# A change to a kernel

A Trainium2 kernel in raw Bass. Each change is traced through the code before it is run; then its result is given, and at the end why.

## The inputs

From the reference program:

~~~python
D_MODEL = 1024
BATCH = 1
SEQ = 512
DEPTH = 1
MEM_LEN = 256
RMS_EPS = 1e-6
RW_HEADS = 8
RW_HEAD_DIM = 64
RW_WIDTH = RW_HEADS * RW_HEAD_DIM
DECAY_LORA = 64
AAA_LORA = 64
LNX_EPS = 64e-5
L2_EPS = 1e-12
SW_HEADS = 8
SW_KV_HEADS = 2
SW_GROUP = SW_HEADS // SW_KV_HEADS
SW_HEAD_DIM = 64
SW_WIDTH = SW_HEADS * SW_HEAD_DIM
SW_KV_WIDTH = SW_KV_HEADS * SW_HEAD_DIM
WINDOW = 128
BLOCK = 128
ROPE_THETA = 10000.0
NEG_INF = -1e30
X_HEADS = 4
X_HEAD_DIM = 128
X_WIDTH = X_HEADS * X_HEAD_DIM
N_BRANCHES = 3
IN_SPLITS = (RW_WIDTH, RW_WIDTH, RW_WIDTH, DECAY_LORA, AAA_LORA, RW_WIDTH,
             SW_WIDTH, SW_KV_WIDTH, SW_KV_WIDTH, SW_WIDTH,
             X_WIDTH, X_WIDTH,
             N_BRANCHES * D_MODEL)
IN_WIDTH = sum(IN_SPLITS)
N_MEM = 256
A_HEADS = 8
HEAD_DIM = 64
A_WIDTH = A_HEADS * HEAD_DIM
IDX_HEADS = 4
IDX_DIM = 64
TOPK_MAX = 256
Q_BLOCK = 128
B_GROUPS = 8
B_WIDTH = D_MODEL - A_WIDTH
CONV_B_WIDTH = 31
MIX_WIDTH = A_WIDTH + B_WIDTH
D_FF = 2816
def setup_inputs(seed=0):
    out = dict(first_inputs(seed))
    for name, value in second_inputs(seed + 1).items():
        if name != "x":
            out[name + "_2"] = value
    return out
def setup_inputs(seed=0):
    import zlib
    import numpy as np
    out = dict(_drawn_inputs(seed))
    spreads = {}
    factors = {'mem_norm_g': 8.0,
     'w2': 3.443,
     'a0': 2.819,
     'k_k': 3.345,
     'lnx_g': 2.698,
     'lnx_b': 8.0,
     'q_norm_g': 8.0,
     'k_norm_g': 8.0,
     'sinks': 8.0,
     'xq_norm_g': 8.0,
     'xk_norm_g': 8.0,
     'norm_mix_g_2': 3.431,
     'conv_b_b_2': 3.574,
     'ln_b_g_2': 5.698,
     'ln_b_b_2': 7.142,
     'norm_cross_g_2': 8.0,
     'norm_mem_g_2': 8.0,
     'norm_ffn_g_2': 3.988,
     'ffn_conv_b_2': 6.032,
     'norm_final_g_2': 2.952}
    for name, (base, spread) in spreads.items():
        noise = np.random.default_rng([zlib.crc32(name.encode()), seed]).standard_normal(out[name].shape)
        drawn = base * np.exp(spread * noise) if base else spread * noise
        out[name] = __import__('jax').numpy.asarray(drawn.astype(out[name].dtype))
    for name, factor in factors.items():
        out[name] = (out[name] * factor).astype(out[name].dtype)
    return out
~~~

## The kernel

This version passes the check below. Parts that the changes do not touch are left out, as marked.

~~~python
import math
from contextlib import ExitStack
import numpy as np
import concourse.bass as bass
from concourse import mybir
P = 128
T = 512
NT = T // P
D = 1024
KD = D // P
M = 256
HD = 64
C = 64
# ... lines 14 to 73 left out
    after = np.where(col > row, MASKED, 0.0)
# ... lines 75 to 80 left out
        self.sem, self.n = sem, 0
    def inc(self, ins):
        ins.then_inc(self.sem, 1)
        self.n += 1
def build(nc, xt, memt, mem2t, weights, cols_d, cst_d, wa2_d, pos_d, pos2_d, out_d):
# ... lines 86 to 90 left out
    ADD, SUB, MUL, MAX, MIN = ALU.add, ALU.subtract, ALU.mult, ALU.max, ALU.min
    with ExitStack() as ctx:
        def sb(name, shape, dt=f32):
            return ctx.enter_context(nc.sbuf_tensor(name, shape, dt))
        def signal(name):
            return Signal(ctx.enter_context(nc.semaphore(name)))
# ... lines 97 to 107 left out
        arena = sb("arena", [P, ARENA])
# ... lines 109 to 121 left out
        kk, bb = take(4, T), take(4, T)
# ... lines 123 to 141 left out
        bT, kT, vT = take(T), take(T), take(T)
        aT = take(8, P)
        RB = take(8, P)
        RK = tmp[:, 1:4:2, :]
        AK = take(8, C)
        WU = take(8, P)
        pair_of_chunks = WU.rearrange("p a b -> p (a b)")
        AB, XX = (pair_of_chunks[:, i * 8 * C:(i + 1) * 8 * C].rearrange("p (a b) -> p a b", a=8) for i in range(2))
        XT, YT = take(8, C), take(8, C)
        ML = take(2, 8, C)
# ... lines 152 to 166 left out
        vwi = take(NT, 68)
# ... lines 168 to 199 left out
        def set_sums(name, n):
            if name == "front sets":
                at = (v, r)[n % 2]
            elif name == "gates":
                at = gate_sums
            elif name == "gates a":
                at = (bb, kk)[n % 2]
            else:
                at = wsum8[:, n % 2]
            return [at[:, i, :] for i in range(4)]
        bank = [ctx.enter_context(nc.psum_tensor(f"bank{i}", [P, T], f32)) for i in range(2)]
# ... lines 211 to 213 left out
        bank += [vpair[:, 0, :], vpair[:, 1, :], apair[:, 0, :], apair[:, 1, :], opair[:, 0, :], opair[:, 1, :]]
        def col(name, i=0, n=1, of=cols):
            o, m = COLS[name]
            assert i + n <= m
            return of[:, o + i:o + i + n]
        def con(name, i=0, n=P):
            o, m = CST[name]
            return cst[:, o + i * n:o + (i + 1) * n]
        def tok(t, n=P):
            return slice(t * n, (t + 1) * n)
        panel_in = [signal(f"panel_in{s}") for s in range(RING)]
        x_in = [signal(f"x_in{i}") for i in range(4)]
        cst_in, cols_in, wa2_in, pos_in, pos2_in, mem_in, mem2_in, out_done = (signal(n) for n in (
            "cst_in", "cols_in", "wa2_in", "pos_in", "pos2_in", "mem_in", "mem2_in", "out_done"))
        dense_done = signal("dense_done")
        dense_act, dense_dve = signal("dense_read_by_act"), signal("dense_read_by_dve")
        v_done, v_read = signal("vbank_done"), signal("vbank_read")
        a_done, a_read = signal("abank_done"), signal("abank_read")
        o_done, o_read = signal("obank_done"), signal("obank_read")
        act_chain, dve_chain, pool_chain = signal("act_chain"), signal("dve_chain"), signal("pool_chain")
        halves, trig_ready = signal("halves"), signal("trig_ready")
        square_ready, total_ready = signal("square_ready"), signal("total_ready")
        sq_ready, rinv_ready, norm_applied = signal("sq_ready"), signal("rinv_ready"), signal("norm_applied")
        raw_ready, raw_used = signal("raw_ready"), signal("raw_used")
        lora_ready, decay_ready, exps_ready, head_done, rk_ready = (signal(n) for n in (
            "lora_ready", "decay_ready", "exps_ready", "head_done", "rk_ready"))
        th_ready, silu_done = signal("th_ready"), signal("silu_done")
        rope_done = signal("rope_done")
# ... lines 242 to 248 stand in the diff
        block1_done, glu_ready, glu_used, u_ready = (signal(n) for n in ("block1_done", "glu_ready", "glu_used", "u_ready"))
        rel_ready, rel_used = signal("rel_ready"), signal("rel_used")
        tap_ready, tap_added, squares_ready = signal("tap_ready"), signal("tap_added"), signal("conv_squares_ready")
        conv_ready, mix_ready, conv_th = signal("conv_ready"), signal("mix_ready"), signal("conv_th")
        ffn_g, ffn_c, ffn_th, ffn_prod = (signal(n) for n in ("ffn_g", "ffn_c", "ffn_th", "ffn_prod"))
        x_final, x_scaled, scale_ready, h_final = (signal(n) for n in ("x_final", "x_scaled_by_pool", "scale_ready", "h_final"))
        part_done, wsum_ready, h_t_ready, prod_t_ready = (signal(n) for n in (
            "part_done", "weight_sums_ready", "h_sums_ready", "prod_sums_ready"))
        operand_ready, sum_done, sum_read, qc_ready = (signal(n) for n in (
            "operand_sums_ready", "square_sum_done", "square_sum_read", "qc_ready"))
        down_used, x_added, p1_copied = signal("down_used"), signal("x_added"), signal("p1_copied")
        mem_early_in = signal("mem_early_in")
        gate_summed, gate_th = signal("gate_summed"), signal("gate_th")
        t_ready, c_read, gates_th = signal("h_operand_sums_ready"), signal("set_c_bank_read"), signal("gates_th")
        p1_sbuf = tmp[:, 2, HT:T]
        den_ready = signal("den_ready")
        sin_ready, decay_th, u_zero = (signal(n) for n in ("sin_ready", "decay_th", "u_zero"))
        ones_in = signal("ones_in")
        h_ready, h_used = signal("h_ready"), signal("h_used")
# ... lines 268 to 281 left out
        GATE_SETS = len(GATES)
        GATE_PAIRS = 7 + 2 + 2
# ... lines 284 to 309 left out
        GATED = [("dve", 4), ("dve", 4), ("dve", 4), ("act", 2), ("dve", 4), ("dve", 4)] * GATE_SETS
# ... lines 311 to 339 left out
        CHUNKS = []
        for j in range(4):
            edges = [0, 2, 4, 6, 8, 10, 11] if j % 2 == 0 else [0, 1, 3, 5, 7, 9, 11]
            for a, b in zip(edges, edges[1:]):
                CHUNKS.append((j, a, b, len(source)))
                for tile in (j, j + 4):
                    for k0 in (a, a + HF):
                        source += range(DOWN0 + FF * tile + k0, DOWN0 + FF * tile + k0 + b - a)
        for first in (GLU - 64, OUT2 + 32, OUT2 + 32 + 64):
            at = source.index(first)
# ... lines 350 to 369 left out
        for m, (_, a, b, at) in enumerate(CHUNKS):
            if (at + 4 * (b - a)) % PB == 0:
                last_user[at // PB] = chunk_end(m)
# ... lines 373 to 375 left out
        def fast_banks(name, n):
            g = start[name]
            return [bank[g % 2], bank[(g + 1) % 2], bank[2], bank[3]] if n % 2 == 0 else bank[4:8]
# ... lines 379 to 386 left out
        def plain_banks(name, n):
            if name == "front sets":
                six = [*bank[0:4], *bank[6:8]]
# ... lines 390 to 392 left out
        def fast_banks_of_gates(n):
            g = start["gates a"] + n
            return (bank[g % 2], bank[6], bank[(g + 1) % 2], bank[7]) if n % 2 == 0 else (bank[2], bank[4], bank[3], bank[5])
        def set_banks(n):
            return bank[4:8] if n % 2 == 0 else bank[0:4]
        def halves_of(a):
            return a[:, 0:HT], a[:, HT:T]
        def window_jobs():
            jobs = []
            for b in range(NT):
                k0 = max(b - 1, 0) * P
                nk = (b + 1) * P - k0
                for kv in range(2):
                    for u_ in range(2):
                        rows, pairs = slice(64 * u_, 64 * u_ + 64), slice(2 * kv, 2 * kv + 2)
                        score = [[(memq[rows, 2 * kv + i, tok(b)], skd[rows, kv, k0:k0 + nk])] for i in range(2)]
                        pv = [(lambda o, rows=rows: o[rows, 0:2 * P],
                               [(sv[:, k0 // P + s, kv * HD:kv * HD + HD], lambda pt, s=s: pt[:, 2 * s * P:2 * (s + 1) * P])
                                for s in range(nk // P)])]
                        mask = con("causal", 1) if b == 0 else con("band", 0, 2 * P)
                        head = COLS["sinks"][0] + 4 * kv + u_
                        jobs.append((nk, HD ** -0.5, score, mask, cols[:, head:head + 3:2], pv,
                                     lambda o, rows=rows: o[rows, 0:2 * P].rearrange("p (i t) -> p i t", i=2),
                                     yb[rows, pairs, tok(b)], yb[rows, pairs, tok(b)]))
            return jobs
        def memory_jobs():
            jobs = []
            for hd in range(4):
                for j in range(2):
                    score = [[(xq[:, hd, tok(2 * j + u_)], km[:, hd, :])] for u_ in range(2)]
                    pv = [(lambda o: o[:, 0:2 * P],
                           [(vm[:, s, tok(hd)], lambda pt, s=s: pt[:, 2 * s * P:2 * (s + 1) * P]) for s in range(2)])]
                    dst = yc[:, hd, tok(j, 2 * P)]
                    jobs.append((M, P ** -0.5, score, None, None, pv, lambda o: o[:, 0:2 * P], dst, dst))
            return jobs
        def sparse_jobs():
            jobs = []
            for b in range(NT):
                nk = (b + 1) * P
                mask = con("causal", 1) if b == 0 else sel[:, b - 1, 0:nk]
                n = 2 if b < 2 else 1
                for p0 in range(0, 4, n):
                    for u_ in range(2):
                        rows, pairs = slice(64 * u_, 64 * u_ + 64), slice(p0, p0 + n)
                        score = [[(q2[rows, p0 + i, tok(b)], kd[rows, 0:nk])] for i in range(n)]
                        pv = [(lambda o, rows=rows, n=n: o[rows, 0:n * P],
                               [(vwi[:, s, 0:HD], lambda pt, s=s, n=n: pt[:, n * s * P:n * (s + 1) * P]) for s in range(nk // P)])]
                        jobs.append((nk, HD ** -0.5, score, mask, None, pv,
                                     lambda o, rows=rows, n=n: o[rows, 0:n * P].rearrange("p (i t) -> p i t", i=n),
                                     mix[rows, pairs, tok(b)], None))
            return jobs
        def cross_jobs():
            jobs = []
            for hd in (0, 2, 1, 3):
                for j in range(2):
                    score = [[(qc[:, 2 * hd + c, tok(2 * j + u_)], k2[:, 2 * hd + c, :]) for c in range(2)] for u_ in range(2)]
                    pv = [(lambda o, c=c: o[:, 2 * c * P:2 * (c + 1) * P],
                           [(v2[:, s, tok(2 * hd + c)], lambda pt, s=s: pt[:, 2 * s * P:2 * (s + 1) * P]) for s in range(2)])
                          for c in range(2)]
                    jobs.append((M, (2 * P) ** -0.5, score, None, None, pv,
                                 lambda o: o[:, :].rearrange("p (c t) -> p c t", c=2),
                                 oc[:, 2 * hd:2 * hd + 2, tok(j, 2 * P)], None))
            return jobs
        def paired_with(j, first):
            return j >= first and (j - first) % 2 == 0
        def scored_in(i, n, first):
            return [j for j in (i,) if j < min(n, first)] + [j for j in (i, i + 1) if paired_with(i, first) and j < n]
        def weighed_in(i, n, first):
            return [j for j in (i - 3,) if 0 <= j < first and j < n] + [
                j for j in (i - 4, i - 3) if paired_with(i - 4, first) and j < n]
        def taken_in(i, n, first):
            return [j for j in (i - 4,) if 0 <= j < first and j < n] + [
                j for j in (i - 5, i - 4) if paired_with(i - 5, first) and j < n]
        LAST_HALVES = [(KD - 2, slice(0, HT)), (KD - 1, slice(HT, T)), (KD - 2, slice(HT, T)), (KD - 1, slice(0, HT))]
        SCALED_BY_POOL = (6, 7)
# ... lines 468 to 474 stand in the diff
        KEYS_AT = (13, 18, 21, 24)
        APPLY_AT = (15, 19, 22, 25)
        MIXED = [(lwa, 12)] + [(k[:, i, :], 4 + i) for i in range(4)] + [
            (dst[:, i, :], m + i) for i in range(4) for dst, m in ((r, 0), (v, 8))]
        SPLIT = 18
        POOL_TAPS = TAPS - 1 + SPLIT - 1
        def even_fills(i):
            return 1, 1, 1
        def sparse_fills(i):
# ... lines 484 to 489 stand in the diff
            mm = nc.tensor.matmul
            bufs = {"att": (SP, PT), "sq": kk, "lo": sq}
            def slot(i):
                return bufs["lo"][:, i, :] if i < 4 else bufs["sq"][:, i - 4, :]
            def mean_square(i):
                return bb[:, i, :] if i < 4 else kk[:, 1, :]
            def rinv_square(i):
                return SP[:, i, :] if i < 4 else PT[:, 0, :]
            state = {"block": 0, "group": 0, "v": 0, "a": 0, "o": 0, "sq": 0, "total": 0, "h": 0}
            def weight():
                b = state["block"]
# ... lines 501 to 505 left out
            def dense_bank():
# ... lines 507 to 510 left out
                return bank[g % 2]
# ... lines 512 to 514 left out
            def dense_pairs(srcs, n=T, every=2):
                o = dense_bank()
                for c, src in enumerate(srcs):
                    last = mm(o[:, 0:n], weight(), src, start=c == 0, stop=c == len(srcs) - 1)
# ... lines 519 to 525 left out
            def dense_normed(order=range(KD)):
                o = dense_bank()
                w = [weight() for _ in range(KD)]
                for n, c in enumerate(order):
                    state["h"] += 1
                    pe.wait_ge(h_ready.sem, state["h"])
                    last = mm(o[:, :], w[c], h[:, c, :], start=n == 0, stop=n == KD - 1)
                end_group(last)
            def fast_sets(name, src, first_half, second_half, after_set={}, split=()):
                for n in range(FAST):
# ... lines 536 to 539 left out
                    def product(o, lhs, rhs):
                        for k in range(4):
                            last = mm(o, lhs(k), rhs(k), start=k == 0, stop=k == 3)
                        return last
                    def summed(i):
                        pe.wait_ge(wsum_ready.sem, 4 * s + i + 1)
                        return lambda k: sums[i][:, tok(k)]
# ... lines 547 to 575 left out
            def plain_set(name, n, at={}):
# ... lines 577 to 580 left out
                def product(o, lhs, rhs):
                    for k in range(4):
                        last = mm(o, lhs(k), rhs(k), start=k == 0, stop=k == 3)
                    return last
                def summed(i):
                    pe.wait_ge(wsum_ready.sem, 4 * s + i + 1)
                    return lambda k: sums[i][:, tok(k)]
# ... lines 588 to 717 left out
            def take_bank(kind):
                b0, done, read = rings[kind]
                n = state[kind]
                state[kind] += 1
                if n >= 2:
                    pe.wait_ge(read.sem, n - 1)
                return bank[b0 + n % 2]
            def take_pair(kind):
                _, _, read = rings[kind]
                n = state[kind]
                state[kind] += 2
                if n:
                    pe.wait_ge(read.sem, n)
                return {"v": vpair, "a": apair, "o": opair}[kind]
# ... lines 732 to 748 left out
            def attention(jobs, work=iter(()), fills=even_fills, inject={}, first=99):
# ... lines 750 to 777 left out
                for i in range(n + 3):
# ... lines 779 to 783 left out
                    if 2 <= i <= n + 1:
# ... lines 785 to 794 left out
                        a_done.inc(last)
# ... lines 796 to 802 left out
            def memory_keys(g):
                o = dense_bank()
                for n in range(2):
                    w = [weight() for _ in range(KD)]
                    for i, c in enumerate(MEM_ORDER):
                        if g == 0 and n == 0:
                            next_h()
                        last = mm(o[:, n * M:(n + 1) * M], w[c], memg[:, c, :], start=i == 0, stop=i == KD - 1)
# ... lines 811 to 817 left out
            single("a", con("ones"), mem_squares[:, MEM_ORDER[0], :], M)
# ... lines 819 to 826 left out
            norm_sums(con("ones"), 2, 1, M)
            fill(work)
            norm_sums(con("ones"), 2, 1, M, first=2)
            fill(work, 4 + 7 + 2)
            norm_sums(con("ones"), 2, 1)
            fill(work)
            norm_sums(con("ones"), 2, 1, first=2)
# ... lines 834 to 838 left out
            norm_sums(con("head_ones"), 2, 1)
            finish(work)
            work = dense_tokens_pairs(h, NT)
            fill(work, 2)
            norm_sums(con("head_ones"), 2, 1, first=2)
            fill(work, 4)
            norm_sums(con("head_ones"), 1, 1, first=4)
# ... lines 846 to 849 left out
            def decay_sums(i):
                pe.wait_ge(lora_ready.sem, 1)
                single("a", wa2[0:64, tok(i)], lwa[0:64, :])
                single("a", wa2[64:128, tok(i)], lwa[64:128, :])
            def bonus_sum(i):
                pe.wait_ge(rk_ready.sem, i + 1)
                single("v", con("head_ones"), E[0])
# ... lines 857 to 863 left out
            inject[KK_AT].append(lambda: norm_sums(con("head_ones"), 4, 1))
# ... lines 865 to 870 left out
            n_ml = 0
            pe.wait_ge(head_done.sem, 4)
            heads = [(2 * i + b, i, 64 * b, 4 * b + i) for i in range(4) for b in range(2)]
            for t in range(NT):
                def gram(o, lhs, rhs):
                    last = [None, None]
                    for hd, i, p0, _ in heads:
                        last[hd % 2] = mm(o[:, hd % 2, tok(i)], lhs[p0:p0 + 64, i, tok(t)], rhs[p0:p0 + 64, i, tok(t)],
                                          start=True, stop=True)
                    return last
                def chunk_gram(o, slot_, lhs, rhs):
                    last = [None, None]
                    for hd, i, p0, _ in heads:
                        at = (4 * slot_ + i) * C
                        for c in range(2):
                            cols_ = tok(2 * t + c, C)
                            last[hd % 2] = mm(o[64 * c:64 * c + 64, hd % 2, at:at + C], lhs[p0:p0 + 64, i, cols_],
                                              rhs[p0:p0 + 64, i, cols_], start=True, stop=True)
                    return last
                def crossed_gram(o, lhs, rhs):
                    for hd, i, p0, _ in heads:
                        if hd % 2:
                            for c in range(2):
                                cols_ = tok(2 * t + c, C)
# ... lines 895 to 917 stand in the diff
                        last = nc.tensor.transpose(o[:, tok(i)], src[:, i, tok(t)], con("ident"))
                    a_done.inc(last)
                o = take_pair("v")
                v_done.inc(chunk_gram(o, 0, bb, kk)[0])
                v_done.inc(crossed_gram(o, bb, kk))
                o = take_pair("o")
                for last in gram(o, bb, r):
                    o_done.inc(last)
                if t == 0:
                    pe.wait_ge(o_read.sem, gates_from)
                fill(work, 4)
                o = take_pair("v")
                chunk_gram(o, 0, kk, bb)
                for last in chunk_gram(o, 1, k, kk):
                    v_done.inc(last)
                transposed(kk)
                transposed(v)
# ... lines 935 to 964 stand in the diff
                            v_done.inc(last)
                fill(work, 4)
# ... lines 967 to 973 stand in the diff
                pe.wait_ge(gram_ready.sem, 3 * t + 3)
                o = take_bank("v")
                for hd, i, p0, at in heads:
                    last = mm(o[p0:p0 + 64, tok(i)], WU[:, at, 0:HD], RB[:, at, :], start=True, stop=True)
                v_done.inc(last)
                o = take_bank("v")
                for hd, i, p0, at in heads:
                    ov = o[p0:p0 + 64, tok(i)]
                    mm(ov, WU[:, at, HD:P], RB[:, at, :], start=True, stop=False)
                    last = mm(ov, vT[:, tok(hd, HD)], RK[:, hd % 2, tok(i)], start=False, stop=True)
                v_done.inc(last)
                pe.wait_ge(tm_ready.sem, 4 * (t + 1))
                o = take_pair("o")
                last = [None, None]
                for i in range(4):
                    for c in range(2):
                        cr = slice(64 * c, 64 * c + 64)
                        for hd, _, p0, at in heads[2 * i:2 * i + 2]:
                            last[c] = mm(o[p0:p0 + 64, c, tok(i, HD)], WU[cr, at, 0:HD], bT[cr, tok(hd, HD)], start=True, stop=True)
                for ins in last:
                    o_done.inc(ins)
                o = take_pair("v")
                for i in range(4):
                    for c in range(2):
                        cr = slice(64 * c, 64 * c + 64)
                        for hd, _, p0, at in heads[2 * i:2 * i + 2]:
                            mm(o[p0:p0 + 64, c, tok(i, HD)], bT[cr, tok(hd, HD)], WU[cr, at, HD:P], start=True, stop=False)
                            last[c] = mm(o[p0:p0 + 64, c, tok(i, HD)], kT[cr, tok(hd, HD)], vT[cr, tok(hd, HD)], start=False, stop=True)
                for ins in last:
                    v_done.inc(ins)
                fill(work, 4 if 0 < t < NT - 1 else 8)
                pe.wait_ge(mn_ready.sem, t + 1)
                if t == NT - 1:
                    finish(work)
                    last_fill = plain_sets("gates a", 4)
                    pe.wait_ge(o_read.sem, state["o"])
                for c in range(2):
# ... lines 1011 to 1017 left out
                    o = take_bank("v")
                    for hd in range(8):
                        i, p0 = hd // 2, 64 * (hd % 2)
                        last = mm(o[p0:p0 + 64, i * C:(i + 1) * C], s[p0:p0 + 64, i * HD:(i + 1) * HD],
                                  r[p0:p0 + 64, i, tok(cc, C)], start=True, stop=True)
                    v_done.inc(last)
                    if cc < 7:
                        o = take_bank("v")
                        for hd in range(8):
                            i, p0 = hd // 2, 64 * (hd % 2)
                            last = mm(o[p0:p0 + 64, i * HD:(i + 1) * HD], MT[p0:p0 + 64, c, i * HD:(i + 1) * HD],
                                      s[p0:p0 + 64, i * HD:(i + 1) * HD], start=True, stop=True)
                        v_done.inc(last)
                    if c == 0 and t < NT - 1:
                        fill(work, 4)
            fill(last_fill)
            for i in range(4):
                pe.wait_ge(lnx_ready.sem, 1)
                single("v", con("head_ones"), rwy[:, i, :])
                fill(last_fill)
            fill(last_fill)
            pe.wait_ge(v_read.sem, state["v"])
            fill(last_fill, 2)
            bufs["lo"] = gn_sq
            norm_sums(con("head_ones"), 2, 1)
            fill(last_fill)
            norm_sums(con("head_ones"), 2, 1, first=2)
            bufs["lo"] = sq
            finish(last_fill)
            for j in range(8):
                if j == 0:
                    pe.wait_ge(norm_applied.sem, 2 + 8 + 5 + 4 + 4)
                if j == 2:
                    state["total"] += 1
                    pe.wait_ge(total_ready.sem, state["total"])
                    single("a", con("ones"), mem2_squares[:, 0, :], M)
# ... lines 1054 to 1057 left out
            pe.wait_ge(v_read.sem, state["v"])
            pe.wait_ge(o_read.sem, state["o"])
# ... lines 1060 to 1062 left out
            dense_tokens(h, NT, 68)
            work = stream([hs] * 12)
            pe.wait_ge(dense_dve.sem, reads("dve", start["index"] + 1))
            for i in range(2):
                single("v", con("rot2"), qi[:, i, :])
            fill(work, 2)
            pe.wait_ge(dense_act.sem, reads("act", start["index"] + 2))
            single("v", con("rot2"), kraw)
# ... lines 1071 to 1107 left out
            pe.wait_ge(o_read.sem, state["o"])
            pe.wait_ge(v_read.sem, state["v"])
# ... lines 1110 to 1144 left out
            fast_stage("cross o", oc, lambda: pe.wait_ge(o_read.sem, state["o"] - 2), lambda: pe.wait_ge(o_read.sem, state["o"]))
# ... lines 1146 to 1219 left out
        def _(act):
# ... lines 1221 to 1231 left out
            def do(ins, sig=act_chain):
                sig.inc(ins)
                act.wait_ge(sig.sem, sig.n)
# ... lines 1235 to 1242 left out
            def a_in():
                st["a"] += 1
                act.wait_ge(a_done.sem, st["a"])
# ... lines 1246 to 1297 left out
            def read_through(reading, stage_, pairs):
                while reading["done"] < through(stage_, pairs):
                    if stage_[reading["done"]][0] == "act":
                        reading["todo"].pop(0)()
                    reading["done"] += 1
            def attention(jobs, stage_=(), todo=(), fills=even_fills, before={}, first=99, outputs=False):
# ... lines 1304 to 1306 left out
                reading = {"done": 0, "todo": list(todo)}
                for i in range(n + 3 if outputs else n + 2):
# ... lines 1309 to 1324 left out
                    if i < n:
# ... lines 1326 to 1331 left out
                        if mask is None:
                            act.wait_ge(v_done.sem, v_of[i] + 1)
# ... lines 1334 to 1340 left out
                    if 2 <= i <= n + 1:
# ... lines 1342 to 1344 left out
                        if outputs and i >= 4:
                            act.wait_ge(o_done.sem, o_base + i - 3 + paired_with(i - 4, first))
                        elif st["pt"] > 2:
                            act.wait_ge(o_done.sem, st["pt"] - 2 + (i >= 4 and paired_with(i - 4, first)))
# ... lines 1349 to 1352 left out
                    for j in taken_in(i + 1, n, first) if outputs else ():
                        view, dst = jobs[j][6:8]
                        st["o"] += 1
                        act.wait_ge(o_done.sem, st["o"] + paired_with(j, first))
                        do_at(fn(dst, view(bank[6 + (st["o"] - 1) % 2]), ACT.Copy), o_read, st["o"])
                read_through(reading, stage_, 4 * len(stage_))
            def a_read_inc(n=1):
                act.sem_inc(a_read.sem, n)
                a_read.n += n
            def a_pair():
                st["a"] += 2
                act.wait_ge(a_done.sem, st["a"])
                return apair
# ... lines 1366 to 1390 left out
            def memory_value(n):
                copy_dense(vm[:, :, tok(n)], dense_in()[:, 0:M].rearrange("p (s d) -> p s d", s=2))
# ... lines 1393 to 1426 left out
            copy_dense(sv, dense_in()[:, :].rearrange("p (s d) -> p s d", s=NT))
# ... lines 1428 to 1436 left out
            def decay_tanh(i):
# ... lines 1438 to 1442 left out
                do(fn(E[0], o[:, :], ACT.Tanh, bias=col("w0", i, of=half), scale=0.5), decay_th)
                a_read_inc()
                o = a_in()
                do(fn(E[5], o[:, :], ACT.Tanh, bias=col("a0", i, of=half), scale=0.5), decay_th)
                a_read_inc()
# ... lines 1448 to 1460 left out
                      [lambda n=n: silu_in(ya[:, n]) for n in range(4)], before=before, first=8)
            act.wait_ge(head_done.sem, 4)
            act.wait_ge(silu_done.sem, 12)
            reading = {"done": 0, "todo": [gate] * GATE_SETS}
            act.wait_ge(o_read.sem, 24)
            for t in range(NT):
                read_through(reading, GATED, 2 * GATE_PAIRS * t)
                if t:
                    act.wait_ge(mn_ready.sem, t)
                o = a_in()
                crossed(aT[:, :, 0:HD], o[:, :].rearrange("p (i b d) -> p i b d", i=4, b=2))
# ... lines 1472 to 1484 stand in the diff
                    read_through(reading, GATED, 2 * (GATE_PAIRS * t + 1 + l))
                o = a_pair()
                do(fn(WU.rearrange("p (b i) d -> p b (i d)", b=2), o[:, :, :], ACT.Copy), wu_ready)
                a_read_inc(2)
                read_through(reading, GATED, 2 * (GATE_PAIRS * t + 7))
            read_through(reading, GATED, GATE_PAIRS * GATE_SETS)
            act.wait_ge(lnx_ready.sem, 5)
            bufs["lo"] = gn_sq
            norms([rwy[:, i, :] for i in range(4)], 1, 1.0 / HD, col("eps_lnx"))
            bufs["lo"] = sq
            for n in range(4):
# ... lines 1496 to 1516 left out
            copy_dense(vwi, dense_in()[:, 0:NT * 68].rearrange("p (t d) -> p t d", t=NT))
# ... lines 1518 to 1521 left out
            def glu_value(i):
                do(fn(ga[:, i % 2], dense_in()[:, :], ACT.Copy), glu_ready)
                dense_act_inc()
            def taps(n):
                while n and st["tap"] < TAPS + SPLIT:
# ... lines 1527 to 1531 left out
                    else:
# ... lines 1533 to 1535 left out
                        do(fn(cprod[:, k % 4], u[:, i, w:w + T], ACT.Copy, scale=weight_), tap_ready)
# ... lines 1537 to 1539 left out
            def relus(t):
                nk = (2 + t) * P
                for hd in range(4):
# ... lines 1543 to 1547 left out
                    a_read_inc()
# ... lines 1549 to 1574 left out
            def conv_tanh():
                for i in range(4):
                    act.wait_ge(conv_ready.sem, 3 + 4 + i + 1)
                    do(fn(tmp[:, i], mix[:, 4 + i, :], ACT.Tanh, bias=col("ln_b_b", i, of=half), scale=col("ln_b_g", i, of=half)), conv_th)
            attention(sparse_jobs(), CROSSKV,
                      [lambda n=n: copy_dense(k2[:, n, :], dense_in()[:, 0:M]) for n in range(7)] +
                      [lambda n=n: copy_dense(v2[:, :, tok(n, M)], dense_in()[:, :].rearrange("p (s d) -> p s d", s=2)) for n in range(4)] +
# ... lines 1582 to 1635 left out
        def _(dve):
# ... lines 1637 to 1646 left out
            def do(ins, sig=dve_chain):
                sig.inc(ins)
                dve.wait_ge(sig.sem, sig.n)
            def signal_now(sig):
                dve.sem_inc(sig.sem, 1)
                sig.n += 1
            def tt(out, a, b, op, sig=dve_chain):
                do(V.tensor_tensor(out, a, b, op), sig)
# ... lines 1655 to 1660 left out
            def copy(out, a, sig=dve_chain):
                do(V.tensor_copy(out, a), sig)
            def v_in(later=0):
                st["v"] += 1
                dve.wait_ge(v_done.sem, st["v"] + later)
# ... lines 1666 to 1671 left out
            def read_through(reading, stage_, pairs):
                while reading["done"] < through(stage_, pairs):
                    f = reading["todo"].pop(0)
                    if f is not None:
                        f()
                    reading["done"] += 1
# ... lines 1678 to 1768 left out
            def attention(jobs, stage_=(), todo=(), fills=even_fills, after={}, first=99, outputs=True, later={}):
                n = len(jobs)
                reading = {"done": 0, "todo": list(todo)}
# ... lines 1772 to 1794 left out
                for i in range(n + 4):
# ... lines 1796 to 1816 left out
                    for j in taken_in(i, n, first):
# ... lines 1818 to 1823 left out
                        dve.wait_ge(o_done.sem, st["o"] + paired_with(j, first))
# ... lines 1825 to 1951 left out
            def decay_sums(i):
# ... lines 1953 to 1956 left out
                do(V.tensor_tensor_scan(E[1], con("restart", 0, T), E[0], 0.0, MUL, ADD))
                sums = E[1].rearrange("p (c t) -> p c t", t=C)
                tt(gexp[:, i, 0:7], sums[:, 0:7, C - 1], sums[:, 0:7, C // 2 - 1], SUB)
                tt(gexp[:, i, 0:7], gexp[:, i, 0:7], sums[:, 1:8, C // 2 - 1], ADD)
                tt(E[2].rearrange("p (c t) -> p c t", t=C), sums, sums[:, :, C // 2 - 1:C // 2].broadcast_to([P, T // C, C]), SUB)
                tt(E[3], E[2], E[0], SUB, decay_ready)
            def decay_keys(i):
# ... lines 1964 to 1969 left out
                tt(bb[:, i, :], kk[:, i, :], E[5], MUL)
            def decay_apply(i):
# ... lines 1972 to 1974 left out
                tt(bb[:, i, :], bb[:, i, :], E[4], MUL)
# ... lines 1976 to 1978 left out
                tt(bonus[:, i, :], o[:, :], v[:, i, :], MUL, v_read)
                signal_now(head_done)
# ... lines 1981 to 1996 left out
            def first_quarter():
                a, b = halves_of(dense_in())
                copy(c21, a)
# ... lines 2000 to 2009 left out
            def last_quarter():
                a, _ = halves_of(dense_in())
                tt(c12, c12, a, ADD, dense_dve)
                signal_now(gate_summed)
# ... lines 2014 to 2021 left out
                stt(tmp[:, 2] if n % 2 else partial[j], gate_out[:, i, :], 1.0, o[:, :], ADD, MUL, dense_dve)
                if n % 2:
                    tt(partial[j], partial[j], tmp[:, 2], ADD)
            reading = {"done": 0, "todo": [f for n in range(GATE_SETS) for f in (
                first_quarter, second_quarter, third_quarter, last_quarter,
                lambda n=n: gated(n, 0), lambda n=n: gated(n, 1))]}
            def v_pair():
                st["v"] += 2
                dve.wait_ge(v_done.sem, st["v"])
                return vpair
            def o_pair():
# ... lines 2033 to 2042 stand in the diff
                return a.rearrange("p (b i) t -> p b i t", b=2)
            def mask_by_bank(name, i=0):
                return con(name, i, C).unsqueeze(1).unsqueeze(1).broadcast_to([P, 2, 4, C])
            def chunk_product(o, slot_):
                return o[:, :, 4 * slot_ * C:4 * (slot_ + 1) * C].rearrange("p b (i t) -> p b i t", i=4)
            masked = tmp[:, 0].rearrange("p (j t) -> p j t", j=8)
            for t in range(NT):
                read_through(reading, GATED, 2 * GATE_PAIRS * t)
                o = v_pair()
                if t:
                    dve.wait_ge(ml_ready.sem, 5 * t)
                tt(by_bank(AB), chunk_product(o, 0), mask_by_bank("strictC"), MUL, gram_ready)
                for b, part in enumerate((o[:, 0, 0:4 * C], o[:, 1, 4 * C:8 * C])):
                    tt(masked[:, 4 * b:4 * b + 4], part.rearrange("p (i t) -> p i t", i=4),
                       con("levelT", 0, C).unsqueeze(1).broadcast_to([P, 4, C]), MUL, v_read)
                if t:
                    dve.wait_ge(wu_ready.sem, t)
                tt(XT, masked, each_head("ident64", C), ADD, xt_ready)
                if t == 0:
                    dve.wait_ge(silu_done.sem, 12)
                    fast_weights("gates", 0, (0, 1))
                o = v_pair()
                tt(by_bank(masked), chunk_product(o, 0), mask_by_bank("level0"), MUL)
                tt(XX, masked, each_head("ident64", C), ADD, xx_ready)
                tt(by_bank(AK), chunk_product(o, 1), mask_by_bank("strictC"), MUL, gram_ready)
                signal_now(v_read)
                signal_now(v_read)
                o = o_pair()
                tt(RB, o.rearrange("p b (i t) -> p (b i) t", i=4), each_head("inclT", P), MUL, o_read)
                signal_now(o_read)
                if t == 0:
# ... lines 2074 to 2087 stand in the diff
                        tt(RK.rearrange("p b (i t) -> p b i t", i=4), o.rearrange("p b (i t) -> p b i t", i=4),
# ... lines 2089 to 2095 stand in the diff
                tt(rs, rs, o.rearrange("p (i t) -> p i t", i=4), ADD, v_read)
                o = v_in()
                copy(rwy[:, :, tok(t)], o.rearrange("p (i t) -> p i t", i=4), v_read)
                o = o_pair()
                tt(MT.rearrange("p c (i d) -> p c i d", i=4), o[:, :, 0:4 * HD].rearrange("p c (i d) -> p c i d", i=4),
                   con("ident64", 0, HD).unsqueeze(1).unsqueeze(1).broadcast_to([P, 2, 4, HD]), ADD, o_read)
                signal_now(o_read)
                o = v_pair()
                copy(NN, o[:, :, 0:4 * HD], v_read)
                signal_now(v_read)
                signal_now(mn_ready)
                read_through(reading, GATED, 2 * GATE_PAIRS * t + (20 if t == NT - 1 else 18))
                for c in range(2):
                    cc = 2 * t + c
                    src = NN[:, c]
                    if cc:
                        o = v_in()
                        ys = rwy[:, :, tok(cc, C)]
                        tt(ys, ys, o[:, 0:4 * C].rearrange("p (i t) -> p i t", i=4), ADD, v_read)
                        if cc < 7:
                            o = v_in()
                            tt(tmp[:, 2, 0:4 * HD], o[:, 0:4 * HD], NN[:, c], ADD, v_read)
                            src = tmp[:, 2, 0:4 * HD]
                    if cc < 7:
                        tt(St[:, (cc + 1) % 2].rearrange("p (i d) -> p i d", i=4), src.rearrange("p (i d) -> p i d", i=4),
                           gexp[:, :, cc:cc + 1].broadcast_to([P, 4, HD]), MUL, state_ready)
            read_through(reading, GATED, GATE_PAIRS * GATE_SETS)
            signal_now(lnx_ready)
            fast_weights("gates a", 0)
            for i in range(4):
                o = v_in()
                stt(rwy[:, i, :], o[:, :], -1.0 / HD, rwy[:, i, :], MUL, ADD, v_read)
                signal_now(lnx_ready)
# ... lines 2129 to 2142 left out
            for i in range(KD):
                add_square(i, of=mem2_squares)
            plain_take("gates a", 3, gates_a[:, 6:8, :])
            def fast_operand(src, k, n=1):
                def part(k_, late):
                    return src[:, k_:k_ + n, late * HT:late * HT + HT]
                ks = slice(k % 4, k % 4 + n)
# ... lines 2150 to 2158 left out
            def fast_take(name, n):
# ... lines 2160 to 2165 left out
                copy(p1_sbuf, a[:, 0:HT])
# ... lines 2167 to 2170 left out
                tt(uu, u2.unsqueeze(1).broadcast_to([P, 2, HT]), both(c), ADD)
# ... lines 2172 to 2342 left out
            def chunk_sums(m):
                j, k0, k1, at = CHUNKS[m]
# ... lines 2345 to 2451 left out
        def _(pool):
            G = nc.gpsimd
            def do(ins, sig=pool_chain):
                sig.inc(ins)
                pool.wait_ge(sig.sem, sig.n)
# ... lines 2457 to 2465 left out
            for t in range(NT):
                pool.wait_ge(gram_ready.sem, 3 * t + 1)
                for l in range(1, 6):
                    n += 1
                    if n > 2:
                        pool.wait_ge(y_ready.sem, n - 2)
# ... lines 2472 to 2598 left out
~~~

## The check

Each version is built for the chip and then run in the instruction-level simulator with its race detector on. The run must end, and the outputs must be finite and agree with the reference within bounds. A version can fail by a data race, a semaphore race, a deadlock, NaN or inf, wrong values, a read of memory that it has not written, or a refusal by the build. The simulator fills memory that was never written with NaN and refuses most reads of bytes that still belong to an earlier tile.

## Change 1, to the kernel above

~~~diff
--- before.py
+++ after.py
@@ -242,7 +242,8 @@
         bias_ready, exp_done, p_ready, pt_ready = (signal(n) for n in ("bias_ready", "exp_done", "p_ready", "pt_ready"))
         tm_ready, gram_ready, ml_ready, ml_free, wu_ready, state_ready, y_ready = (signal(n) for n in (
             "tm_ready", "gram_ready", "ml_ready", "ml_free", "wu_ready", "state_ready", "y_ready"))
-        xx_ready, xt_ready = signal("xx_ready"), signal("xt_ready")
+        xx_ready, xt_ready = signal("first_xx_ready"), signal("xt_ready")
+        xx_next = signal("xx_of_next_level_ready")
         mn_ready, av_ready = signal("mn_ready"), signal("av_ready")
         lnx_ready = signal("lnx_ready")
         merged_ready = signal("merged_ready")
@@ -468,7 +469,7 @@
         MEM_ORDER = (4, 5, 6, 7, 0, 1, 2, 3)
         v_of_jobs = []
         P_BEFORE = 8 + 16
-        O_BEFORE = P_BEFORE + (2 + 5 + 2) * NT
+        O_BEFORE = P_BEFORE + (2 + 2 * 5 + 2) * NT
         KK_AT = 8
         KK_TILES = {9: (0, 1, 2), 10: (3,)}
         TANH_AT = (11, 17, 20, 23)
@@ -484,6 +485,13 @@
             return (1, 1, 1) if i % 2 == 0 else (1, 0, 1)
         def issued(fills, i):
             return sum(sum(fills(k)) for k in range(i + 1))
+        SIDE = {"b": lambda b, i: b, "i": lambda b, i: i % 2, "s": lambda b, i: b ^ (i % 2)}
+        CROSSED = ("b", "i", "b", "i", "s", "b")
+        TURNED = ("s", "s", "s", "b", "i")
+        def place(kind, b, i):
+            return {"b": 4 * b + i, "i": 4 * (i % 2) + 2 * (i // 2) + b, "s": 4 * (b ^ (i % 2)) + i}[kind]
+        def head_at(kind, at):
+            return [(b, i) for b in range(2) for i in range(4) if place(kind, b, i) == at][0]
         block = ctx.enter_context(nc.Block())
         @block.tensor
         def _(pe):
@@ -895,23 +903,18 @@
                                 last = mm(o[64 - 64 * c:128 - 64 * c, 1, (4 + i) * C:(5 + i) * C], lhs[p0:p0 + 64, i, cols_],
                                           rhs[p0:p0 + 64, i, cols_], start=True, stop=True)
                     return last
-                def quad_products(o, lhs, rhs, crossed_in, crossed_out, n=C):
+                def quad_products(o, banks, lhs, rhs, rows_in, rows_out, n=C):
                     last = [None, None]
-                    for i in range(4):
+                    for q in range(4):
                         for c in range(2):
-                            for b in range(2):
-                                k0, m0 = 64 * (c ^ b if crossed_in else c), 64 * (c ^ b if crossed_out else c)
-                                last[b] = mm(o[m0:m0 + 64, b, i * n:(i + 1) * n], lhs[k0:k0 + 64, 4 * b + i, :],
-                                             rhs(b, i)[k0:k0 + 64, :], start=True, stop=True)
+                            for side in range(2):
+                                b, i = head_at(banks, 4 * side + q)
+                                k0, m0 = (64 * (c ^ (SIDE[rows](b, i) if rows else 0)) for rows in (rows_in, rows_out))
+                                last[side] = mm(o[m0:m0 + 64, side, q * n:(q + 1) * n], lhs(b, i)[k0:k0 + 64, :],
+                                                rhs(b, i)[k0:k0 + 64, :], start=True, stop=True)
                     return last
-                def chunk_products(o, lhs, rhs):
-                    for j in range(8):
-                        for c in range(2):
-                            rows = slice(64 * c, 64 * c + 64)
-                            last = mm(o[rows, tok(j, C)], lhs[rows, j, :], rhs[rows, j, :], start=True, stop=True)
-                    return last
-                def of(buf):
-                    return lambda b, i: buf[:, 4 * b + i, :]
+                def of(buf, kind="b"):
+                    return lambda b, i: buf[:, place(kind, b, i), :]
                 def transposed(src):
                     o = take_bank("a")
                     for i in range(4):
@@ -935,30 +938,36 @@
                 fill(work, 4)
                 for l in range(1, 6):
                     n_ml += 1
+                    rows, next_rows, turned = CROSSED[l - 1], CROSSED[l], TURNED[l - 1]
+                    xx_kind, xt_kind = (CROSSED[l - 2], TURNED[l - 2]) if l > 1 else ("b", "b")
                     pe.wait_ge(ml_ready.sem, n_ml)
-                    pe.wait_ge(xx_ready.sem, n_ml)
-                    o = take_pair("a")
-                    for last in quad_products(o, ML[:, n_ml % 2], of(XX), False, True):
-                        a_done.inc(last)
+                    if l == 1:
+                        pe.wait_ge(xx_ready.sem, t + 1)
+                    else:
+                        pe.wait_ge(xx_next.sem, 4 * t + l - 1)
+                    o = take_pair("v")
+                    for last in quad_products(o, rows, of(ML[:, n_ml % 2]), of(XX, xx_kind), None, rows):
+                        v_done.inc(last)
                     fill(work, 2 if l < 5 else 4)
                     if l == 1:
                         pe.wait_ge(gram_ready.sem, 3 * t + 2)
                         pe.wait_ge(tm_ready.sem, 4 * t + 2)
                         o = take_pair("a")
-                        for last in quad_products(o, AK, lambda b, i: vT[:, tok(2 * i + b, HD)], False, True):
+                        for last in quad_products(o, "b", of(AK), lambda b, i: vT[:, tok(2 * i + b, HD)], None, "b"):
                             a_done.inc(last)
                     pe.wait_ge(y_ready.sem, n_ml)
                     pe.wait_ge(xt_ready.sem, n_ml + t)
                     if l < 5:
-                        o = take_pair("v")
-                        for last in quad_products(o, XT, of(YT), True, False):
-                            v_done.inc(last)
-                    o = take_bank("o")
-                    o_done.inc(chunk_products(o, YT, XT))
-                    if l in (2, 3):
-                        transposed(bb if l == 2 else k)
+                        o = take_pair("a")
+                        for last in quad_products(o, rows, of(XT, xt_kind), of(YT, rows), rows, None):
+                            a_done.inc(last)
+                    o = take_pair("o")
+                    for last in quad_products(o, turned, of(YT, rows), of(XT, xt_kind), rows, next_rows):
+                        o_done.inc(last)
                     if l < 5:
                         fill(work, 2)
+                        if l in (2, 3):
+                            transposed(bb if l == 2 else k)
                     else:
                         o = take_pair("v")
                         for last in gram(o, k, r):
@@ -967,7 +976,7 @@
                 pe.wait_ge(xt_ready.sem, n_ml + t + 1)
                 pe.wait_ge(av_ready.sem, t + 1)
                 o = take_pair("a")
-                for last in quad_products(o, XT, of(aT), True, False, P):
+                for last in quad_products(o, "b", of(XT, TURNED[4]), of(aT), "b", None, P):
                     a_done.inc(last)
                 fill(work, 4)
                 pe.wait_ge(wu_ready.sem, t + 1)
@@ -1472,13 +1481,14 @@
                 a_read_inc()
                 token_rows(vT)
                 for l in range(1, 6):
-                    o = a_pair()
-                    do(fn(YT.rearrange("p (b i) t -> p b (i t)", b=2), o[:, :, 0:4 * C], ACT.Copy), y_ready)
-                    a_read_inc(2)
                     if l == 1:
                         o = a_pair()
                         do(fn(aT.rearrange("p (b i) d -> p b i d", b=2)[:, :, :, HD:P],
                               o[:, :, 0:4 * HD].rearrange("p b (i d) -> p b i d", i=4), ACT.Copy), av_ready)
+                        a_read_inc(2)
+                    if l < 5:
+                        o = a_pair()
+                        do(fn(XX.rearrange("p (b i) t -> p b (i t)", b=2), o[:, :, 0:4 * C], ACT.Copy), xx_next)
                         a_read_inc(2)
                     if l in (2, 3):
                         token_rows(bT if l == 2 else kT)
@@ -2033,10 +2043,6 @@
                 st["o"] += 2
                 dve.wait_ge(o_done.sem, st["o"])
                 return opair
-            def o_single():
-                st["o"] += 1
-                dve.wait_ge(o_done.sem, st["o"])
-                return bank[6 + (st["o"] - 1) % 2]
             def each_head(name, n, i=0):
                 return con(name, i, n).unsqueeze(1).broadcast_to([P, 8, n])
             def by_bank(a):
@@ -2074,14 +2080,14 @@
                     fast_weights("gates", 0, (2, 3))
                 read_through(reading, GATED, 2 * (GATE_PAIRS * t + 2))
                 for l in range(1, 6):
-                    if l < 5:
-                        o = v_pair()
-                        xx2 = XX.rearrange("p (b i) t -> p b (i t)", b=2)
-                        tt(xx2, xx2, o[:, :, 0:4 * C], ADD, xx_ready)
-                        signal_now(v_read)
-                        signal_now(v_read)
-                    o = o_single()
-                    tt(XT, XT, o.rearrange("p (j t) -> p j t", j=8), ADD, xt_ready)
+                    o = v_pair()
+                    tt(YT.rearrange("p (b i) t -> p b i t", b=2), chunk_product(o, 0),
+                       con("ident64", 0, C).unsqueeze(1).unsqueeze(1).broadcast_to([P, 2, 4, C]), ADD, y_ready)
+                    signal_now(v_read)
+                    signal_now(v_read)
+                    o = o_pair()
+                    copy(XT.rearrange("p (b i) t -> p b (i t)", b=2), o[:, :, 0:4 * C], xt_ready)
+                    signal_now(o_read)
                     signal_now(o_read)
                     if l == 5:
                         o = v_pair()
@@ -2089,7 +2095,7 @@
                            con("inclT").unsqueeze(1).unsqueeze(1).broadcast_to([P, 2, 4, P]), MUL, gram_ready)
                         signal_now(v_read)
                         signal_now(v_read)
-                    read_through(reading, GATED, 2 * (GATE_PAIRS * t + 2 + l))
+                    read_through(reading, GATED, 2 * (GATE_PAIRS * t + 2 + l) - 1)
                 read_through(reading, GATED, 2 * GATE_PAIRS * t + 17)
                 rs = r[:, :, tok(t)]
                 o = v_in()
~~~

### Trace

1. The diff, in order.
   - Signals: `xx_ready` is renamed inside its semaphore, and `xx_next` is new.
   - `O_BEFORE`: 9 becomes 14 o-bank uses per `t`.
   - New helpers `SIDE`, `CROSSED`, `TURNED`, `place`, `head_at`.
   - `quad_products` gains bank and row kinds; `chunk_products` goes; `of` takes a kind.
   - PE levels: product 1 moves from the a pair to the v pair, product 2 from v to a, product 3 from one o bank to an o pair. `fill(work, 2)` moves ahead of `transposed`.
   - Final `quad_products` for `WU` uses `TURNED[4]`.
   - ACT: the `YT` copy goes; an `XX` copy comes on `xx_next`, after the `av` copy.
   - DVE: `o_single` goes; `YT` gets product plus `ident64` on `y_ready`; `XT` becomes a copy; `read_through` ends one pair earlier.

2. Algebra. The old form was XX += XT'·YT and XT += YT'·XT, with YT = ML'·XX. The new form stores YT = I + ML'·XX and replaces XX by XT'·YT and XT by YT'·XT. Expanding gives X + XMX both ways. Does the identity survive crossed rows? Crossing swaps the 64-row halves. The old and new uses both treat `con("ident64", 0, C)` as one 64-column block over 128 partitions for both chunks, already added to the crossed `masked` for `XT`. It is the same in each half, so the sum holds.

3. Do two row tiles hit one bank × quadrant? The Trainium skill's PSUM page says unordered TensorE writes from different row tiles of one tiling mode into one bank × quadrant collide. For a fixed side and m0, k0 must be fixed, so SIDE[rows_in]^SIDE[rows_out] must equal the side.
   - Products 1 and 2 use banks `rows` with one end None: `place` puts "b" at side b, "i" at i%2, "s" at b^(i%2). These match.
   - Product 3, rows to next rows: l=1 b,i gives s; l=2 i,b gives s; l=3 b,i gives s; l=4 i,s gives b; l=5 s,b gives i. `TURNED` is s,s,s,b,i.
   - `WU`: rows_in "b", banks "b".
   
   Every product keeps one row tile per bank half.

4. Are the heads found where they were stored? `place("i")` is 4*(i%2)+2*(i//2)+b: (b,i) = (0,0),(1,0),(0,2),(1,2) go to 0..3, the rest to 4..7, a bijection; "s" likewise, so `head_at` always finds one. `XX` written at level l in places `rows` is read at l+1 as `CROSSED[l+1-2]`, the same entry. `XT` leaves level l in places `TURNED[l-1]` with rows `CROSSED[l]`, and is read with exactly these. At the end `XT` has rows "b", places "i", and the `WU` product asks for those; `aT` stays kind "b". The generator's `rows` is its own variable, so the outer one is untouched.

5. Semaphore counts.
   - `xx_ready`: DVE raises it once per t; PE waits t+1. `xx_next`: ACT raises 4 per t; PE waits 4t+l-1, so t=0, l=2 waits 1 and t=3, l=5 waits 16.
   - `y_ready`: DVE now raises 5 per t; PE waits 5t+l. Pool's `n - 2` wait still follows product 1's read of that `ML` slot, because DVE first waits `v_done`.
   - `xt_ready`: 6 per t; PE waits 6t+l, finally 6t+6.
   - o: `take_pair` adds 2 per level, DVE signals `o_read` twice. From 24 the end is 24+56 = 80 = `O_BEFORE`.
   
   All agree.

6. The a-bank order. PE at l=1: av pair, then product 2 pair; ACT takes av, then XX, with `a_read_inc(2)` after each. At l=2 and 3: pair, then the transpose; ACT copies XX, then `token_rows`. After l=3 the count is odd, so l=4 takes a pair at an odd index; `take_pair` waits for all earlier reads, so both banks are free. At l=5 there is no a use until `WU`.

7. Buffer reuse.
   - `XX` is the second half of `WU`. ACT's XX write follows product 2, which PE finishes after product 1 read XX; matmuls complete in program order per the Trainium skill's TensorE page. The next t's DVE write waits `wu_ready`.
   - `YT` at l+1 is written after product 1 of l+1, behind product 3 of l. `XT` is copied after product 3, behind product 2.
   - `AB`'s last Pool reader finishes before `ml_ready` for l=5, which precedes `WU`.
   
   Each write has a semaphore behind its reader.

8. Operands: `YT` is a DVE tensor_tensor with one PSUM input and a 4-D broadcast constant, the form already used for `mask_by_bank`. `XT` and `XX` are copies from PSUM by DVE and ACT. All are legal.

9. Do the shifted fills deadlock? By the counts 4, 2 and 8, with cc=0 presumably skipped in lines 1011 to 1017, PE's position in pairs is 4 before levels; then 5,6; 7,8; 9,10; 11,12; 14. DVE reads through 5,7,9,11,13. Taking gate groups as ending at 2,4,6,7,9,11,13,15, with two rotating banks:
   - the group starting at 7 (l=2 second fill) needs the one ending at 6, read after DVE's l=2, whose product 3 was already issued;
   - the one starting at 11 (l=4 second) needs the one ending at 9, read after DVE's l=3;
   - the one starting at 13 (l=5) needs the one ending at 11, read after l=4.
   
   No cycle among these.

10. The moved fill at l=3: it starts the group at 9, which needs the group ending at 7, labelled "act" in `GATED`. ACT pops `gate` only after l=3, after `token_rows` on the transpose that now follows this fill. Would PE wait for ACT here? `last_quarter` reads that bank on DVE and signals `dense_dve` in `tt(c12, c12, a, ADD, dense_dve)`, then `gate_summed`. So the printed release is DVE's, reached after l=2. The body of `gate` and `reads` are left out. DVE's `gated` at 9 needs ACT's gate, but PE goes on to the transpose without it.

11. Forecast: layouts, counts and row tiles all agree. The riskiest new access is ACT overwriting `XX` while PE uses it, closed by the `a_pair` wait on product 2 and by `xx_next`. What remains uncertain is the moved fill against the unseen `gate`; the printed `dense_dve` line favours a pass.

Verdict before the run: it passes the check (chance of passing: 80 in 100).

### Result

The version passed the check.

## Why change 1 passed

A near version failed with a data race:

~~~text
RaceCondition: Single-core race (core 0)
WRITE(arena) without proper synchronization with prior op READ(arena) which is PE instruction #3219, but this WRITE is only synchronized with PE instructions through #3216.
Prior Instruction I-4126 :  PE Matmult wait:S[obank_read]>=80 out=[dt.float32@opair_set:[[1024, 64], [1, 256]]] in=[dt.float32@arena_set+25480:[[32768, 128], [1, 256]], dt.float32@arena_set+14336:[[32768, 128], [1, 64]]] start_tensor_calc=True stop_tensor_calc=True tile_size=(128, 64) tile_position=(0, 0)  update:S[obank_done]++1
[cut]
~~~

From that version to this one:

~~~diff
--- before.py
+++ after.py
@@ -470,5 +470,5 @@
         v_of_jobs = []
         P_BEFORE = 8 + 16
-        O_BEFORE = P_BEFORE + (2 + 5 + 2) * NT
+        O_BEFORE = P_BEFORE + (2 + 2 * 5 + 2) * NT
         KK_AT = 8
         KK_TILES = {9: (0, 1, 2), 10: (3,)}
@@ -2044,8 +2044,4 @@
                 dve.wait_ge(o_done.sem, st["o"])
                 return opair
-            def o_single():
-                st["o"] += 1
-                dve.wait_ge(o_done.sem, st["o"])
-                return bank[6 + (st["o"] - 1) % 2]
             def each_head(name, n, i=0):
                 return con(name, i, n).unsqueeze(1).broadcast_to([P, 8, n])
~~~

The change moves product 3 from one o bank to a pair per level: `o = take_pair("o")`, with `o_done` and `o_read` now raised twice per level. Each `t` now counts 2 for the `RB` pair, 2 * 5 for the levels and 2 for `MT`: 14. From 24, four trips end at 24 + 56 = 80. `O_BEFORE = P_BEFORE + (2 + 2 * 5 + 2) * NT` gives 80 too, and that line keeps later o-bank waits right.

In the near version the old line gives 24 + 9 * 4 = 60, 20 short. Waits based on it can be met by increments of the chunk loop. The message fits: PE #3219 waits `obank_read>=80`, writes 64 rows by 256 columns at the start of the o pair, with start and stop both set. That is the shape of the first sparse job, likely. The unordered arena write is likely a probability buffer reused too early: `act.wait_ge(o_done.sem, o_base + i - 3 + paired_with(i - 4, first))` is such a guard. The message names no writer, and the lines using `O_BEFORE` are left out. The other difference, the unused `o_single`, emits nothing.

The rule comes from code and message: a hand-kept semaphore base must equal the increments made before it.

The trace in hindsight. The forecast was right. Step 5 decided it: its recount, 24 + 56 = 80, is the one that the near version fails. It did not name what depends on that count, and step 11 put the greatest risk at `XX` instead.

Recounted: fills reach pair 4 before the levels and 14 at l=5, DVE reads through 5, 7, 9, 11, 13, and the row tiles agree with `TURNED`.

Steps 9 and 10 rested on the left-out `fill`, `through` and `gate`; step 7's `AB` reader on left-out Pool lines. The result settles the deadlock doubt of steps 9 and 10 in the simulator; a run on the chip is not run.

To carry over. When a change alters how many banks a loop takes from a counted ring, recount every hand-written base for that ring's semaphores; a base left too low lets a later wait pass on the loop's own increments.
